# A change to a kernel

A Trainium2 kernel in raw Bass. Each change is traced through the code before it is run; then its result is given, and at the end why.

## The inputs

From the reference program:

~~~python
D_MODEL = 1024
BATCH = 1
SEQ = 256
DEPTH = 1
GRID_W = 64
MEM_LEN = 256
MEM_HEADS = 4
MEM_HEAD_DIM = 128
HEAD_DIM = 64
NA_HEADS = 8
NA_WIN_ROWS = 8
NA_WIN_COLS = 16
DIL_GROUPS = ((128, 1), (512, 4), (2048, 16))
DIL_HEADS_PER_GROUP = 4
DIL_HEADS = DIL_HEADS_PER_GROUP * len(DIL_GROUPS)
DIL_BLOCK = 128
T5_BUCKETS = 32
T5_MAX_DIST = 1024
N_EXPERTS = 32
TOP_K = 4
D_FF = D_MODEL
SWIGLU_ALPHA = 1.702
SWIGLU_LIMIT = 7.0
MOE_BLOCK = 128
RMS_EPS = 1e-6
NEG_INF = -1e30
N_BRANCH = 3
WIDTH_A = NA_HEADS * HEAD_DIM
WIDTH_B = DIL_HEADS * HEAD_DIM
WIDTH_B_OUT = DIL_HEADS_PER_GROUP * HEAD_DIM
WIDTH_C = MEM_HEADS * MEM_HEAD_DIM
IN_COLS = 3 * WIDTH_A + 3 * WIDTH_B + WIDTH_C + N_BRANCH * D_MODEL
kernel_name = "hybrid_gated_na_dilated_mem_moe_encoder"
_drawn_inputs = setup_inputs
def setup_inputs(seed: int = 0) -> dict:
    key = jax.random.key(seed)
    ks = jax.random.split(key, 24)
    f32 = jnp.float32
    nrm = lambda k, shape, s: jax.random.normal(k, shape, f32) * s
    L = DEPTH
    return {
        "x": nrm(ks[0], (BATCH, SEQ, D_MODEL), 1.0),
        "mem": nrm(ks[1], (BATCH, MEM_LEN, D_MODEL), 1.0),
        "attn_norm_g": 1.0 + nrm(ks[2], (L, D_MODEL), 0.02),
        "mem_norm_g": 1.0 + nrm(ks[3], (L, D_MODEL), 0.02),
        "w_in": nrm(ks[4], (L, D_MODEL, IN_COLS), D_MODEL ** -0.5),
        "w_mem_kv": nrm(ks[5], (L, D_MODEL, 2 * WIDTH_C), D_MODEL ** -0.5),
        "na_rpb": nrm(ks[6], (L, NA_HEADS, 2 * NA_WIN_ROWS - 1, 2 * NA_WIN_COLS - 1), 0.2),
        "t5_rel_bias": nrm(ks[7], (T5_BUCKETS, DIL_HEADS), 0.2),
        "w_branch_a": nrm(ks[8], (L, WIDTH_A, D_MODEL), WIDTH_A ** -0.5),
        "w_branch_b": nrm(ks[9], (L, WIDTH_B_OUT, D_MODEL), WIDTH_B_OUT ** -0.5),
        "w_branch_c": nrm(ks[10], (L, WIDTH_C, D_MODEL), WIDTH_C ** -0.5),
        "w_out": nrm(ks[11], (L, D_MODEL, D_MODEL), D_MODEL ** -0.5),
        "ffn_norm_g": 1.0 + nrm(ks[12], (L, D_MODEL), 0.02),
        "router_w": nrm(ks[13], (L, D_MODEL, N_EXPERTS), D_MODEL ** -0.5),
        "router_b": nrm(ks[14], (L, N_EXPERTS), 0.01),
        "expert_w_gate_up": nrm(ks[15], (L, N_EXPERTS, D_MODEL, 2 * D_FF), D_MODEL ** -0.5),
        "expert_b_gate_up": nrm(ks[16], (L, N_EXPERTS, 2 * D_FF), 0.02),
        "expert_w_down": nrm(ks[17], (L, N_EXPERTS, D_FF, D_MODEL), D_FF ** -0.5),
        "expert_b_down": nrm(ks[18], (L, N_EXPERTS, D_MODEL), 0.02),
        "final_norm_g": 1.0 + nrm(ks[19], (D_MODEL,), 0.02),
    }
def setup_inputs(seed=0):
    import zlib
    import numpy as np
    out = dict(_drawn_inputs(seed))
    spreads = {}
    factors = {'mem_norm_g': 5.021,
     'expert_b_gate_up': 5.124,
     'expert_b_down': 5.932,
     'final_norm_g': 8.055,
     'na_rpb': 2.867,
     't5_rel_bias': 6.426,
     'router_b': 3.416}
    for name, (base, spread) in spreads.items():
        noise = np.random.default_rng([zlib.crc32(name.encode()), seed]).standard_normal(out[name].shape)
        drawn = base * np.exp(spread * noise) if base else spread * noise
        out[name] = __import__('jax').numpy.asarray(drawn.astype(out[name].dtype))
    for name, factor in factors.items():
        out[name] = (out[name] * factor).astype(out[name].dtype)
    return out
~~~

## The kernel

This version passes the check below. Parts that the changes do not touch are left out, as marked.

~~~python
import math
from contextlib import ExitStack
import numpy as np
import concourse.bass as bass
from concourse import mybir
F32 = mybir.dt.float32
F32R = mybir.dt.float32r
I32 = mybir.dt.int32
ALU = mybir.AluOpType
ACT = mybir.ActivationFunctionType
AX_X = mybir.AxisListType.X
P = 128
D = 1024
KC = D // P
S = 256
T = S // P
MEM = 256
GRID_W, WIN_COLS, WIN_ROWS = 64, 16, 8
NA_HEADS, HD = 8, 64
DIL = (1, 4, 16)
DIL_WINDOW = (128, 512, 2048)
GROUP_HEADS = 4
DIL_HEADS = GROUP_HEADS * len(DIL)
MEM_HEADS, MEM_HD = 4, 128
T5_BUCKETS, T5_MAX_DIST = 32, 1024
EXPERTS, TOP_K = 32, 4
ALPHA, LIMIT, EPS = 1.702, 7.0, 1e-6
NEG = -1e30
SENTINEL = -3e38
REPLACED = -3.2e38
NO_SLOT = 4096.0
BLK = 64
CHUNK = 2048
RING = 16
FRONT_RING = 6
SPLIT_SLOT = 6
SCORE_SLOT = 10
FRONT_SLOT = 12
FRONT_WORK = 19200
IMAGES = 3
EXPERT_CHUNKS = 12
MAX_OVERFLOW = S * TOP_K // BLK
REL = 2 * S
IMG = 3 * P
SLOTS_W = 256
FRONT = ([("mem", i) for i in range(4)] + [("in", i) for i in (15, 16)] + [("in", i) for i in range(15)]
# ... lines 47 to 50 left out
NF = len(FRONT)
OUT0 = NF - 4
LAST_A, ONLY_B = FRONT.index(("branch_a", 1)), FRONT.index(("branch_b", 0))
PLAIN = [sum(not kind.startswith("branch") for kind, _ in FRONT[:i]) for i in range(NF + 1)]
MERGE_BANK = (6, 7, 2, 3)
UNITS = [("C", 0, 0), ("C", 1, 0)] + [("A", j, 0) for j in range(4)] + [("B", j, g) for j in range(2) for g in range(3)]
NU = len(UNITS)
OUTPUT_OF = [0, 1, 2, 3, 4, 5, 6, 6, 6, 7, 7, 7]
TURN_LAG, PV_LAG = 3, 4
STEP_AFTER = {6: 0, 7: 1, 10: 2, 11: 3, 12: 4, 13: 5, 18: 6, 19: 7, 20: 8, 22: 9, 23: 10, 24: 11, 27: 12, 28: 13, 29: 14,
              30: 15}
T5_STORE_AFTER = 11
STEP_SLOT = {s: i for i, s in STEP_AFTER.items()}
IMAGE_AFTER = {u: 9 if u < 2 + IMAGES else STEP_SLOT[u - IMAGES] + FRONT_RING for u in range(2, NU)}
EARLY_AFTER = {36: (0, 1), 37: (2, 3), 38: (4, 5)}
EARLY = 6
QK_DONE, QKV_DONE = {"C": 6, "A": 10, "B": 18}, {"C": 6, "A": 12, "B": 21}
QKT = {0: 0, 1: 2, 2: 4, 3: 6, 6: 8, 7: 10, 8: 12, 9: 14, 10: 16, 11: 18, 15: 20, 16: 22}
V_COL = {4: 0, 5: 256, 12: 512, 13: 768, 14: 1024}
Q_SCALE = {0: HD ** -0.5, 1: HD ** -0.5, 6: HD ** -0.5, 7: HD ** -0.5, 8: HD ** -0.5,
           15: MEM_HD ** -0.5, 16: MEM_HD ** -0.5}
GATE_BRANCH = {**{i: (0, i - 17) for i in range(17, 21)}, **{i: (1, i - 25) for i in range(25, 29)},
               **{i: (0, i - 21) for i in range(21, 25)}}
def image_rows(u):
    kind, j, g = UNITS[u]
    return 2 * j if kind == "A" else NA_HEADS + g * GROUP_HEADS + 2 * j
def unit_blocks(u):
    kind, j, g = UNITS[u]
    if kind == "A":
        return j, 4 + j, 128 * j
    b = g * 2 + j
    return 8 + b, 14 + b, 512 + 128 * b
PART_PAIRS = ((0, 0), (1, 0), (0, 1))
def output_blocks(o):
    kind, j, _ = UNITS[last_unit_of(o)]
    return {"C": (20 + 2 * j, 2), "A": (j, 1), "B": (16 + j, 1)}[kind]
def last_unit_of(o):
    return max(u for u in range(NU) if OUTPUT_OF[u] == o)
def build(nc, t):
# ... lines 90 to 95 left out
    b_gu = t["expert_b_gate_up"]
    na_rows = t["na_rows"]
    t5_scratch = nc.dram_tensor("t5_scratch", [DIL_HEADS, REL], F32, kind="Internal").ap()
    with ExitStack() as ctx:
        def sb(name, shape, dt=F32):
            return ctx.enter_context(nc.sbuf_tensor(name, shape, dt))
        def sem(name):
            return ctx.enter_context(nc.semaphore(name))
        ident = sb("ident", [P, P])
        earlier = sb("earlier", [P, P])
        ones = sb("ones", [P, P])
        na_mask = sb("na_mask", [P, GRID_W])
# ... lines 108 to 113 left out
        h_at = nc.sbuf_base - 2 * KC * S * 4
        rw = sb("router_w_sb", [P, KC, EXPERTS])
        rb = sb("router_b_sb", [P, EXPERTS])
        stack4 = sb("stack4", [P, EXPERTS])
        sumsq = sb("sumsq", [P, 4, T])
        rstd = sb("rstd", [P, 4, T])
        row_max = sb("row_max", [P, NU, 4])
        neg_max = sb("neg_max", [P, 8, 4])
# ... lines 122 to 126 left out
        FRONT0, MOE0 = FRONT_SLOT * CHUNK, RING * CHUNK
        arena = nc.alloc_sbuf_tensor_at("arena", [P, FRONT0 + FRONT_WORK], F32, offset=base)
        ring = arena[:, 0:RING * CHUNK].rearrange("p (r c) -> p r c", r=RING)
        def split_at(name, at, *dims):
            return nc.alloc_sbuf_tensor_at(name, [P, *dims], F32R, offset=base + 4 * at)
        def area(off, *dims):
            n = int(np.prod(dims))
            assert off + n <= FRONT0 + FRONT_WORK
            flat = arena[:, off:off + n]
            if len(dims) == 2:
                return flat.rearrange("p (a b) -> p a b", a=dims[0])
            if len(dims) == 3:
                return flat.rearrange("p (a b c) -> p a b c", a=dims[0], b=dims[1])
            if len(dims) == 4:
                return flat.rearrange("p (a b c d) -> p a b c d", a=dims[0], b=dims[1], c=dims[2])
            return flat
# ... lines 143 to 149 left out
        onehot = area(FRONT0 + 10496, REL)[0:T5_BUCKETS + 3, :]
# ... lines 151 to 158 left out
        mergedHL = split_at("merged_T_parts", RING * CHUNK, 2, KC, S)
        mHL = split_at("mem_T_parts", FRONT0 + 4352, 2, KC, MEM)
        XT = nc.alloc_sbuf_tensor_at("gathered_T", [P, 2, KC, 2 * BLK], F32, offset=h_at)
        place = [MOE0]
        def moe(*dims):
            at = place[0]
            place[0] += int(np.prod(dims))
            return area(at, *dims)
        brow = moe(2 * D)
        b_dn = moe(D)[0:EXPERTS, :]
        final_g = moe(D)
        iota = moe(D)
        x1T = area(place[0], KC, S)
        P_pair = moe(T, 2 * BLK)
        PW = moe(T, 2 * BLK)
        WT = moe(2, S)
        gate_c, up_c, sig = moe(512), moe(512), moe(512)
        aT = moe(4, P)
        y_sb = moe(512)
        logits, top8, replaced = moe(T, 40), moe(T, 8), moe(T, 40)
        mask, neg_top = moe(T, EXPERTS), moe(T)
        prob, prob_m, w_sum, w_inv, w_sel = moe(T, EXPERTS), moe(T, EXPERTS), moe(T), moe(T), moe(T, EXPERTS)
        keys = moe(T, EXPERTS + 4)
# ... lines 182 to 191 left out
        ps = ctx.enter_context(nc.psum_tensor("ps", [P, 8, 512], F32))
        landed = [sem(f"landed{i}") for i in range(RING)]
        first_in, t5_in_done, consts_in = sem("first_in"), sem("t5_in_done"), sem("consts_in")
# ... lines 195 to 197 left out
        image_in = [sem(f"image_in{i}") for i in range(IMAGES)]
        iota_in, b_dn_in, final_g_in = sem("iota_in"), sem("b_dn_in"), sem("final_g_in")
        branch_evac = sem("branch_evac")
        brow_in = [sem(f"brow_in{i}") for i in range(2)]
        out_saved = sem("out_saved")
        chunk_used = sem("chunk_used")
        gcols_ps, gcols_ok = sem("gcols_ps"), sem("gcols_ok")
# ... lines 205 to 220 left out
        merged_ready = sem("merged_ready")
# ... lines 222 to 228 left out
        gate_ready, gu_drained, sig_ready = sem("gate_ready"), sem("gu_drained"), sem("sig_ready")
# ... lines 230 to 236 left out
        def front_landed(eng, i):
            eng.wait_ge(landed[i % FRONT_RING], 16 * (i // FRONT_RING + 1))
        def ring_slot(c):
            return (c + SCORE_SLOT) % RING
        def front_fills(r):
            return len(range(r, NF, FRONT_RING)) if r < FRONT_RING else 0
        def bcast(ap, axis, n):
            dims = [list(d) for d in ap.ap]
            return bass.AP(ap.tensor, ap.offset, dims[:axis] + [[0, n]] + dims[axis:])
        def reversed_tiles(ap):
            dims = [list(d) for d in ap.ap]
            step, n = dims[-1]
            return bass.AP(ap.tensor, ap.offset + (P - 1) * step, dims[:-1] + [[P * step, n // P], [-step, P]])
        def output_parts(o):
            b, n = output_blocks(o)
            src = ps[:, 4 + o % 2, 0:n * S]
            if UNITS[last_unit_of(o)][0] == "C":
                return qkP[:, b:b + 2, :], mkP[:, b - 20:b - 18, :], src.rearrange("p (h q) -> p h q", h=2)
            low = b + (4 if b < 4 else 2)
            return (qkP[:, b, :].rearrange("p (t q) -> p t q", t=T), qkP[:, low, :].rearrange("p (t q) -> p t q", t=T),
                    reversed_tiles(src))
        @block.sync
        def _(sp):
            def load_weights(e, j, r):
                if j < KC:
                    src = w_gu[bass.ds(e, 1), :, j, :].rearrange("o p c -> (o p) c")
                    dst = ring[:, r, :]
                else:
                    src = w_dn[bass.ds(e, 1), :, 2 * (j - KC):2 * (j - KC) + 2, :].rearrange("o p k c -> (o p) k c")
                    dst = ring[:, r, :].rearrange("p (k c) -> p k c", k=2)
                sp.dma_start(dst, src).then_inc(landed[r], 16)
# ... lines 268 to 305 left out
                    rows, row = (na_rows, row) if row < NA_HEADS else (t5_scratch, row - NA_HEADS)
                    sp.dma_start(image[:, (u - 2) % IMAGES], bass.AP(rows.tensor, row * REL, [[1, P], [REL, 2], [1, IMG]])
                                 ).then_inc(image_in[(u - 2) % IMAGES], 16)
            def load_bias(e, bias_slot):
                sp.dma_start(brow[64 * bias_slot:64 * bias_slot + 1, :], b_gu[0, bass.ds(e, 1), :]
                             ).then_inc(brow_in[bias_slot], 16)
            def load_expert(e, c, bias_slot, wait_for):
                for j in range(EXPERT_CHUNKS):
                    r = ring_slot(c + j)
                    wait_for(j)
                    if j == 0:
                        load_bias(e, bias_slot)
                    load_weights(e, j, r)
            def first_lap(n):
                def wait_for(j):
                    c = EXPERT_CHUNKS * n + j
                    r = ring_slot(c)
                    if j == 0 and n >= 2:
                        sp.wait_ge(chunk_used, NF + EXPERT_CHUNKS * (n - 2) + 1)
                    if c >= RING:
                        sp.wait_ge(chunk_used, NF + c - RING + 1)
                    elif r < FRONT_RING:
                        sp.wait_ge(chunk_used, max(i for i in range(NF) if i % FRONT_RING == r) + 1)
                    elif r < SCORE_SLOT:
                        sp.wait_ge(chunk_used, NF)
                return wait_for
            sp.wait_ge(merged_ready, 4)
            sp.dma_start(iota, bass.AP(t["iota"].tensor, 0, [[0, P], [1, D]])).then_inc(iota_in, 16)
            for j in range(EARLY, EXPERT_CHUNKS):
                if j == EXPERT_CHUNKS - 1:
                    sp.wait_ge(chunk_used, NF)
                    sp.dma_start(b_dn, t["expert_b_down"].rearrange("l e c -> (l e) c")).then_inc(b_dn_in, 16)
                    load_bias(0, 0)
                first_lap(0)(j)
                load_weights(0, j, ring_slot(j))
            sp.dma_start(final_g, bass.AP(t["final_norm_g"].tensor, 0, [[0, P], [1, D]])).then_inc(final_g_in, 16)
            for e in range(1, 4):
                load_expert(e, EXPERT_CHUNKS * e, e % 2, first_lap(e))
            with sp.Fori(1, EXPERTS // 4) as it:
                for q in range(4):
                    def wait_for(j):
                        sp.wait_ge(chunk_used, it * (4 * EXPERT_CHUNKS) + (NF + EXPERT_CHUNKS * q + j - RING + 1))
                    load_expert(it * 4 + q, EXPERT_CHUNKS * q, q % 2, wait_for)
            sp.wait_ge(routed, 1)
            n_over = sp.value_load(ovf[0:1, MAX_OVERFLOW:MAX_OVERFLOW + 1], min_val=0, max_val=MAX_OVERFLOW)
            with sp.If(0 < n_over):
                with sp.Fori(0, MAX_OVERFLOW) as b:
                    with sp.If(b < n_over):
                        e_b = sp.value_load(ovf[0:1, bass.ds(b, 1)], min_val=0, max_val=EXPERTS - 1)
                        def wait_for(j):
                            sp.wait_ge(chunk_used, b * EXPERT_CHUNKS + (NF + EXPERT_CHUNKS * (EXPERTS - 1) + j + 1))
                        load_expert(e_b, 0, 0, wait_for)
            for tt in range(T):
                sp.wait_ge(final_ready, 2 * tt + 2)
                sp.dma_start(t["out"].rearrange("b (t p) d -> (b p) t d", p=P)[:, tt, :], final[:, tt, :]).then_inc(out_saved, 16)
            sp.wait_ge(out_saved, 32)
        @block.gpsimd
        def _(pool):
            pool.wait_ge(mem_in[1], 16)
            pool.dma_start(na_mask[:], t["na_mask"]).then_inc(consts_in, 16)
            pool.dma_start(earlier[:], t["earlier"]).then_inc(consts_in, 16)
            pool.dma_start(stack4[:], t["stack4"]).then_inc(consts_in, 16)
            pool.dma_start(rw[:], t["router_w"].rearrange("l (k p) e -> (l p) k e", p=P)).then_inc(consts_in, 16)
            pool.dma_start(rb[:], bass.AP(t["router_b"].tensor, 0, [[0, P], [1, EXPERTS]])).then_inc(consts_in, 16)
            for i in range(NF):
                front_landed(pool, i)
                for h in range(2):
                    half = slice(h * CHUNK // 2, (h + 1) * CHUNK // 2)
                    pool.wait_ge(high_ready, 2 * i + h + 1)
                    last = nc.gpsimd.tensor_tensor(wHL[:, i % 2, 1, half], ring[:, i % FRONT_RING, half],
                                                   wHL[:, i % 2, 0, half].bitcast(F32), ALU.subtract)
                last.then_inc(low_ready, 1)
            pool.wait_ge(rstd_ready, 1)
            for tt in range(T):
                last = nc.gpsimd.tensor_scalar(xn[:, tt, :], x[:, tt, :], rstd[:, 2, tt:tt + 1], None, ALU.mult)
            last.then_inc(normed, 1)
        @block.tensor
        def _(pe):
            def mm(out, lhsT, rhs, start, stop, **kw):
                return nc.tensor.matmul(out, lhsT, rhs, start=start, stop=stop, **kw)
            def turn(src, m, first_bank):
                pe.wait_ge(normed, m + 1)
                for k in range(KC):
                    for tt in range(T):
                        last = nc.tensor.transpose(ps[:, first_bank + k // 2, (k % 2) * S + tt * P:(k % 2) * S + (tt + 1) * P],
                                                   src[:, tt, k * P:(k + 1) * P], ident[:])
                    if k % 2:
                        last.then_inc(turned, 1)
# ... lines 394 to 450 left out
            def turn_x1(s):
                pe.wait_ge(front_evac, PLAIN[OUT0 + s + 1])
                for k in range(2):
                    for tt in range(T):
                        last = nc.tensor.transpose(ps[:, 2 + s, k * S + tt * P:k * S + (tt + 1) * P],
                                                   x[:, tt, (2 * s + k) * P:(2 * s + k + 1) * P], ident[:])
                last.then_inc(x1_turned, 1)
            def router_part(s):
                pe.wait_ge(x1T_dve if s % 2 else x1T_act, s // 2 + 1)
                for k in range(2):
                    last = mm(ps[32 * s:32 * s + EXPERTS, 6, 0:S], rw[:, 2 * s + k, :], x1T[:, 2 * s + k, :], k == 0, k == 1)
                return last
            def parts_of_chunk(i, a, k, kc):
                if a == 0 and k % (kc // 2) == 0:
                    pe.wait_ge(high_ready, 2 * i + 1 + k // (kc // 2))
                if a == 2 and k == 0:
                    pe.wait_ge(low_ready, i + 1)
            def turn_merged(q):
                pe.wait_ge(merged_ready, q + 1)
                for k in range(2):
                    for tt in range(T):
                        last = nc.tensor.transpose(ps[:, MERGE_BANK[q], k * S + tt * P:k * S + (tt + 1) * P],
                                                   xn[:, tt, (2 * q + k) * P:(2 * q + k + 1) * P], ident[:])
                last.then_inc(turned, 1)
# ... lines 475 to 540 left out
                if ONLY_B < i < OUT0:
                    turn_merged(i - ONLY_B - 1)
            turn_x1(3)
            pe.wait_ge(consts_in, 80)
            for c in range(4):
                last = router_part(c)
            last.then_inc(parts_ps, 1)
# ... lines 548 to 558 left out
            def gather_half(half, width, bank=3):
                for k in range(4):
                    for tt in range(T):
                        last = mm(ps[:, bank, k * P:k * P + width], xn[:, tt, (4 * half + k) * P:(4 * half + k + 1) * P],
                                  P_pair[:, tt, 0:width], tt == 0, tt == T - 1)
                last.then_inc(gathered, 1)
            def scatter(by_bank=None):
                for tt in range(T):
                    for hn in range(2):
                        if by_bank and tt + hn:
                            last.then_inc(by_bank, 1)
                        last = mm(ps[:, 4 + 2 * tt + hn, :], WT_of[0][64 * hn:64 * hn + 64, tt * P:(tt + 1) * P],
                                  y_sb[64 * hn:64 * hn + 64, :], False, False, skip_group_check=True)
                if by_bank:
                    last.then_inc(by_bank, 1)
            WT_of = [None]
            def bias_rows(n, bias_slot, bias_fill):
                pe.wait_ge(brow_in[bias_slot], bias_fill)
                pe.wait_ge(gu_drained, n + 1)
                for b in range(2):
                    for h in range(2):
                        mm(ps[64 * h:64 * h + 64, b, :], ones[64 * bias_slot:64 * bias_slot + 1, 0:BLK],
                           brow[64 * bias_slot:64 * bias_slot + 1, b * D + 512 * h:b * D + 512 * (h + 1)], True, False)
            def expert(n, c, fills, wt_slot, xt, xt_fill, gather, next_bias, wait_rows=None, one_wt=False):
                def slot(j):
                    return ring_slot(c + j)
                def chunk_landed(j):
                    pe.wait_ge(landed[slot(j)], (fills + ((c + j) // RING + 1 + front_fills(slot(j)))) * 16)
                if wait_rows:
                    wait_rows()
                for k in range(KC):
                    chunk_landed(k)
                    for b in range(2):
                        for h in range(2):
                            last = mm(ps[64 * h:64 * h + 64, b, :], xt[:, k, :],
                                      ring[:, slot(k), b * D + 512 * h:b * D + 512 * (h + 1)], False, k == KC - 1)
                    last.then_inc(chunk_used, 1)
                    if k == 3:
                        if WT_of[0] is not None:
                            pe.wait_ge(y_ready, n)
                        if one_wt:
                            scatter()
                        pe.wait_ge(PW_ready, n + 1)
                        for tt in range(T):
                            last = nc.tensor.transpose(ps[:, 3, tt * P:(tt + 1) * P], PW[:, tt, :], ident[:])
                        last.then_inc(WT_ps, 1)
                if WT_of[0] is None:
                    open_sums()
                elif not one_wt:
                    scatter()
                WT_of[0] = WT[:, wt_slot, :]
                gather()
                pe.wait_ge(act_ready, n + 1)
                for f in range(4):
                    last = nc.tensor.transpose(ps[:, 2, f * P:(f + 1) * P], sig[:, f * P:(f + 1) * P], ident[:])
                last.then_inc(aT_ps, 1)
                if next_bias:
                    next_bias()
                pe.wait_ge(aT_ready, n + 1)
                pe.wait_ge(XT_ready, xt_fill)
                for j in range(KC, EXPERT_CHUNKS):
                    chunk_landed(j)
                    for kk in range(2):
                        k = 2 * (j - KC) + kk
                        for hn in range(2):
                            last = mm(ps[64 * hn:64 * hn + 64, 3, :], aT[:, k % 4, BLK * (k // 4):BLK * (k // 4) + BLK],
                                      ring[:, slot(j), kk * D + 512 * hn:kk * D + 512 * (hn + 1)],
                                      k == 0, k == KC - 1)
                    last.then_inc(chunk_used, 1)
# ... lines 628 to 631 left out
            def open_sums():
                pe.wait_ge(wT_ok, 1)
                pe.wait_ge(b_dn_in, 16)
                for tt in range(T):
                    for hn in range(2):
                        mm(ps[:, 4 + 2 * tt + hn, :], wT_sel[:, tt * P:(tt + 1) * P], b_dn[:, 512 * hn:512 * (hn + 1)],
                           True, False, skip_group_check=True)
# ... lines 639 to 642 left out
            def four_experts(it, last_four=False):
                for q in range(4):
                    n = it * 4 + q
                    def gather():
                        pe.wait_ge(P_ready, it * 2 + (q // 2 + 2))
                        pe.wait_ge(WT_ready, n + 1)
                        gather_half(q % 2, 2 * BLK)
                    def wait_rows():
                        pe.wait_ge(XT_ready, n + 2)
                    def next_bias():
                        bias_rows(n + 1, (q + 1) % 2, (it * 2 + ((q + 1) // 2 + 1)) * 16)
                    expert(n, EXPERT_CHUNKS * q, it * 3, q % 2,
                           XT[:, q // 2, :, BLK * (q % 2):BLK * (q % 2) + BLK], n + 3, gather,
                           None if last_four and q == 3 else next_bias, None if q % 2 else wait_rows)
            bias_rows(0, 0, 16)
            four_experts(0)
            with pe.Fori(1, EXPERTS // 4 - 1) as it:
                four_experts(it)
            four_experts(EXPERTS // 4 - 1, True)
            n_over = pe.value_load(ovf[0:1, MAX_OVERFLOW:MAX_OVERFLOW + 1], min_val=0, max_val=MAX_OVERFLOW)
            with pe.If(0 < n_over):
                with pe.Fori(0, MAX_OVERFLOW) as b:
                    with pe.If(b < n_over):
# ... lines 666 to 670 left out
                            gather_half(half, BLK)
                        pe.wait_ge(XT_ready, b * 2 + (EXPERTS + 4))
                        WT_of[0] = WT[:, 1, :]
                        bias_rows(n, 0, (b + (EXPERTS // 2 + 1)) * 16)
                        expert(n, 0, b + EXPERTS * EXPERT_CHUNKS // RING, 1, XT[:, 0, :, 0:BLK], b * 2 + (EXPERTS + 4),
                               lambda: pe.wait_ge(WT_ready, n + 1), None, one_wt=True)
            pe.wait_ge(y_ready, EXPERTS)
            with pe.If(0 < n_over):
# ... lines 679 to 682 left out
        def _(act):
            def square_sums(src, junk, m, arrive=None):
                for tt in range(T):
                    if arrive:
                        act.wait_ge(arrive[tt], 16)
                    last = nc.scalar.activation(junk[:, tt, :], src[:, tt, :], ACT.Square, accum_out=sumsq[:, m, tt:tt + 1])
                last.then_inc(sq_done, 1)
                act.wait_ge(sq_done, m + 1)
                nc.scalar.activation(rstd[:, m, :], sumsq[:, m, :], ACT.Sqrt, scale=1.0 / D, bias=eps[:, 0:1]
                                     ).then_inc(std_ready, 1)
            def high_of_turned(parts, turn_no, gain, banks, first=0):
                for q, bank in enumerate(banks, first):
                    act.wait_ge(turned, 4 * turn_no + q + 1)
                    if gain is None:
                        last = nc.scalar.copy(parts[:, 0, 2 * q:2 * q + 2, :], ps[:, bank, :].rearrange("p (k t) -> p k t", k=2))
                    else:
                        for k in (2 * q, 2 * q + 1):
                            last = nc.scalar.mul(parts[:, 0, k, :], ps[:, bank, (k % 2) * S:(k % 2 + 1) * S],
                                                 g_cols[:, gain * KC + k:gain * KC + k + 1])
                    last.then_inc(h_high, 1)
            def high_part(i):
                front_landed(act, i)
                if i >= 2:
                    act.wait_ge(chunk_used, i - 1)
                for h in range(2):
                    half = slice(h * CHUNK // 2, (h + 1) * CHUNK // 2)
                    nc.scalar.copy(wHL[:, i % 2, 0, half], ring[:, i % FRONT_RING, half]).then_inc(high_ready, 1)
# ... lines 710 to 718 left out
            def exps(u):
                kind, j, g = UNITS[u]
                o = OUTPUT_OF[u]
                act.wait_ge(max_ready, o + 1)
                for hh in range(2):
                    for tt in range(T):
                        p = scores[:, u % 4, hh, tt, :]
                        last = nc.scalar.activation(p, p, ACT.Exp, bias=neg_max[:, o, 2 * hh + tt:2 * hh + tt + 1],
                                                    accum_out=exp_sum[:, u, 2 * hh + tt:2 * hh + tt + 1])
                last.then_inc(exp_done, 1)
# ... lines 729 to 793 left out
                    last.then_inc(x1T_act, 1)
            act.wait_ge(sums_ready, 1)
            nc.scalar.activation(rstd[:, 2, :], sumsq[:, 2, :], ACT.Sqrt, scale=1.0 / D, bias=eps[:, 0:1]).then_inc(std_ready, 1)
            act.wait_ge(top_ready, 1)
            for tt in range(T):
                last = nc.scalar.activation(prob[:, tt, :], logits[:, tt, 0:EXPERTS], ACT.Exp, bias=neg_top[:, tt:tt + 1])
            last.then_inc(probs_exp, 1)
            def move_gathered(half, xt, width, count_before, bank=3):
                act.wait_ge(gathered, count_before + 1)
                for k in range(4):
                    c = 4 * half + k
                    last = nc.scalar.mul(xt[:, c, 0:width], ps[:, bank, k * P:k * P + width],
                                         g_cols[:, 2 * KC + c:2 * KC + c + 1])
                last.then_inc(XT_ready, 1)
            for half in range(2):
                move_gathered(half, XT[:, 0], 2 * BLK, half, 3 - half)
            def expert(n, wt_slot, gathered_next):
                act.wait_ge(WT_ps, n + 2)
                nc.scalar.copy(WT[:, wt_slot, :], ps[:, 3, 0:S]).then_inc(WT_ready, 1)
                act.wait_ge(gate_ready, n + 1)
                nc.scalar.activation(sig, gate_c, ACT.Sigmoid, scale=ALPHA).then_inc(sig_ready, 1)
                gathered_next()
                act.wait_ge(chunk_used, NF + EXPERT_CHUNKS * (n + 1))
                nc.scalar.copy(y_sb, ps[:, 3, :]).then_inc(y_ready, 1)
# ... lines 818 to 843 left out
        def _(dve):
            vec = nc.vector
            links = [0]
            def link(i):
                links[0] += 1
                i.then_inc(dve_chain, 1)
                dve.wait_ge(dve_chain, links[0])
            def normalise(src, dst, m):
                dve.wait_ge(std_ready, m + 1)
                link(vec.reciprocal(rstd[:, m, :], rstd[:, m, :]))
                for tt in range(T):
                    last = vec.tensor_scalar(dst[:, tt, :], src[:, tt, :], rstd[:, m, tt:tt + 1], None, ALU.mult)
                last.then_inc(normed, 1)
# ... lines 857 to 869 left out
            def merge(y, gate_buf, lo, width, add):
                m, g = xn[:, :, lo:lo + width], gates[:, gate_buf, :, lo:lo + width]
                if not add:
                    return vec.tensor_tensor(m, g, y, ALU.mult)
                link(vec.tensor_tensor(g, g, y, ALU.mult))
                return vec.tensor_tensor(m, m, g, ALU.add)
# ... lines 876 to 890 left out
            for i, (kind, n) in enumerate(FRONT):
# ... lines 892 to 920 left out
                if i in STEP_AFTER:
                    s = STEP_AFTER[i]
                    if s < NU:
# ... lines 924 to 927 left out
                        if kind_u != "C":
                            b = (s - 2) % IMAGES
                            dve.wait_ge(image_in[b], 16 * ((s - 2) // IMAGES + 1))
                            if kind_u == "A":
                                dve.wait_ge(consts_in, 80)
                                im = image[:, b].rearrange("p h (r c) -> p (h r) c", c=GRID_W)
                                link(vec.tensor_tensor(im, im, bcast(na_mask[:], 1, 2 * IMG // GRID_W), ALU.add))
                        for tt in range(T):
# ... lines 936 to 1006 left out
            vec.tensor_copy(wT_sel, ps[0:EXPERTS, 1, 0:S]).then_inc(wT_ok, 1)
            def gather_matrix(col, width, slots):
                for tt in range(T):
                    last = vec.tensor_scalar(P_pair[:, tt, col:col + width], slots, keys_at[0][:, tt, keys_at[1]], None,
                                             ALU.is_equal)
                return last
            keys_at = [keys, slice(0, 1)]
            dve.wait_ge(iota_in, 16)
            gather_matrix(0, BLK, iota[:, 0:BLK])
            keys_at[1] = slice(1, 2)
            gather_matrix(BLK, BLK, iota[:, 0:BLK]).then_inc(P_ready, 1)
            link(vec.tensor_scalar(extra, count, float(BLK), None, ALU.is_gt))
            for lim in (2 * BLK, 3 * BLK):
                link(vec.tensor_scalar(tmp_a[:, 0, :], count, float(lim), None, ALU.is_gt))
                link(vec.tensor_tensor(extra, extra, tmp_a[:, 0, :], ALU.add))
# ... lines 1022 to 1030 left out
            link(vec.tensor_scalar(ovf_f, ovf_f, float(EXPERTS - 1), None, ALU.min))
            link(vec.tensor_copy(ovf[:, 0:MAX_OVERFLOW], ovf_f))
            vec.tensor_copy(ovf[:, MAX_OVERFLOW:], ends[:, EXPERTS - 1:EXPERTS]).then_inc(routed, 1)
            def expert(n, key_tile, slots, e):
                dve.wait_ge(WT_ps, n + 1)
                for tt in range(T):
                    last = vec.tensor_scalar(PW[:, tt, :].rearrange("p (a s) -> p a s", a=2), bcast(slots, 1, 2),
                                             key_tile[:, tt, e], w_sel[:, tt, e], ALU.is_equal, ALU.mult)
                last.then_inc(PW_ready, 1)
                dve.wait_ge(chunk_used, NF + EXPERT_CHUNKS * n + KC)
                vec.tensor_scalar(gate_c, ps[:, 0, :], LIMIT, None, ALU.min).then_inc(gate_ready, 1)
                vec.tensor_scalar(up_c, ps[:, 1, :], -LIMIT, LIMIT, ALU.max, ALU.min).then_inc(gu_drained, 1)
                dve.wait_ge(gate_ready, n + 1)
                dve.wait_ge(gu_drained, n + 2)
                vec.scalar_tensor_tensor(up_c, up_c, 1.0, gate_c, ALU.add, ALU.mult).then_inc(prod_ready, 1)
                dve.wait_ge(prod_ready, n + 1)
                dve.wait_ge(sig_ready, n + 1)
                vec.tensor_tensor(sig, up_c, sig, ALU.mult).then_inc(act_ready, 1)
                dve.wait_ge(aT_ps, n + 1)
                vec.tensor_copy(aT, ps[:, 2, :].rearrange("p (f s) -> p f s", f=4)).then_inc(aT_ready, 1)
            with dve.Fori(0, EXPERTS // 4) as it:
                for q in range(4):
# ... lines 1053 to 1056 left out
                            keys_at[1] = bass.ds(n + (2 + a), 1)
                            last = gather_matrix(BLK * a, BLK, iota[:, 0:BLK])
                        last.then_inc(P_ready, 1)
                    expert(n, keys, iota[:, 0:BLK], bass.ds(n, 1))
            dve.wait_ge(routed, 1)
            n_over = dve.value_load(ovf[0:1, MAX_OVERFLOW:MAX_OVERFLOW + 1], min_val=0, max_val=MAX_OVERFLOW)
            with dve.If(0 < n_over):
                with dve.Fori(0, MAX_OVERFLOW) as b:
                    with dve.If(b < n_over):
                        e_b = dve.value_load(ovf[0:1, bass.ds(b, 1)], min_val=0, max_val=EXPERTS - 1)
                        slots = iota[:, bass.ds(b * BLK, BLK)]
                        dve.wait_ge(gathered, b * 2 + (EXPERTS + 2))
                        keys_at[0], keys_at[1] = okeys, bass.ds(e_b, 1)
                        gather_matrix(0, BLK, slots).then_inc(P_ready, 1)
                        expert(b + EXPERTS, okeys, slots, bass.ds(e_b, 1))
            for b in range(2 * T):
                tt, cols = b // 2, slice(512 * (b % 2), 512 * (b % 2) + 512)
                dve.wait_ge(sums_done, b + 1)
# ... lines 1075 to 1083 left out
def t5_bucket(rel):
    half = T5_BUCKETS // 2
    exact = half // 2
    n = np.abs(rel)
    large = exact + (np.log(np.maximum(n, 1).astype(np.float32) / exact) / math.log(T5_MAX_DIST / exact)
                     * (half - exact)).astype(np.int32)
    return np.where(rel > 0, half, 0) + np.where(n < exact, n, np.minimum(large, half - 1))
def constants():
    rel = np.arange(REL) - (S - 1)
    onehot = np.zeros((T5_BUCKETS + 3, REL), np.float32)
    onehot[t5_bucket(rel), np.arange(REL)] = 1.0
# ... lines 1095 to 1097 left out
    group = np.zeros((3, DIL_HEADS), np.float32)
# ... lines 1099 to 1101 left out
    start = np.clip(col - WIN_COLS // 2, 0, GRID_W - WIN_COLS)
    ok = (col[None] >= start[:, None]) & (col[None] < start[:, None] + WIN_COLS)
    na_mask = np.tile(np.where(ok, 0.0, NEG).astype(np.float32), (P // GRID_W, 1))[::-1].copy()
    return {"bucket_onehot": onehot, "group_of_head": group, "na_mask": na_mask, "ident": np.eye(P, dtype=np.float32),
            "stack4": np.tile(np.eye(EXPERTS, dtype=np.float32), (4, 1)),
            "earlier": np.triu(np.ones((P, P), np.float32), 1), "iota": np.arange(D, dtype=np.float32)}
_DIRECT = ["x", "mem", "w_in", "w_mem_kv", "t5_rel_bias", "w_branch_a", "w_branch_b", "w_branch_c", "w_out", "router_w",
           "router_b", "expert_w_gate_up", "expert_b_gate_up", "expert_w_down", "expert_b_down", "final_norm_g"]
def kernel(**inputs):
# ... lines 1111 to 1123 left out
    t = {n: nc.dram_tensor(f"in_{n}", a.shape, mybir.dt.from_np(a.dtype), kind="ExternalInput").ap()
         for n, a in arrays.items()}
    t["out"] = nc.dram_tensor("out_0", (1, S, D), F32, kind="ExternalOutput").ap()
# ... lines 1127 to 1130 left out
~~~

## The check

Each version is built for the chip and then run in the instruction-level simulator with its race detector on. The run must end, and the outputs must be finite and agree with the reference within bounds. A version can fail by a data race, a semaphore race, a deadlock, NaN or inf, wrong values, a read of memory that it has not written, or a refusal by the build. The simulator fills memory that was never written with NaN and refuses most reads of bytes that still belong to an earlier tile.

## Change 1, to the kernel above

~~~diff
--- before.py
+++ after.py
@@ -115,6 +115,7 @@
         rw = sb("router_w_sb", [P, KC, EXPERTS])
         rb = sb("router_b_sb", [P, EXPERTS])
         stack4 = sb("stack4", [P, EXPERTS])
+        pick_raw = sb("pick_raw", [P, 2, EXPERTS + 1])
         sumsq = sb("sumsq", [P, 4, T])
         rstd = sb("rstd", [P, 4, T])
         row_max = sb("row_max", [P, NU, 4])
@@ -159,22 +160,26 @@
         mergedHL = split_at("merged_T_parts", RING * CHUNK, 2, KC, S)
         mHL = split_at("mem_T_parts", FRONT0 + 4352, 2, KC, MEM)
         XT = nc.alloc_sbuf_tensor_at("gathered_T", [P, 2, KC, 2 * BLK], F32, offset=h_at)
+        bias_raw = nc.alloc_sbuf_tensor_at("bias_raw", [P, 2, 512], F32, offset=h_at + 4 * 2 * KC * 2 * BLK)
+        bias_parts = nc.alloc_sbuf_tensor_at("bias_parts", [P, 2, 512], F32R, offset=h_at + 4 * (2 * KC * 2 * BLK + 2 * 512))
         place = [MOE0]
         def moe(*dims):
             at = place[0]
             place[0] += int(np.prod(dims))
             return area(at, *dims)
-        brow = moe(2 * D)
+        pick = split_at("pick", place[0], 2, 2 * BLK)
+        moe(2 * 2 * BLK)
         b_dn = moe(D)[0:EXPERTS, :]
         final_g = moe(D)
+        sig, y_sb = moe(512), moe(512)
+        place[0] = MOE0 + 2 * KC * S
         iota = moe(D)
         x1T = area(place[0], KC, S)
         P_pair = moe(T, 2 * BLK)
         PW = moe(T, 2 * BLK)
         WT = moe(2, S)
-        gate_c, up_c, sig = moe(512), moe(512), moe(512)
+        gate_c, up_c = moe(512), moe(512)
         aT = moe(4, P)
-        y_sb = moe(512)
         logits, top8, replaced = moe(T, 40), moe(T, 8), moe(T, 40)
         mask, neg_top = moe(T, EXPERTS), moe(T)
         prob, prob_m, w_sum, w_inv, w_sel = moe(T, EXPERTS), moe(T, EXPERTS), moe(T), moe(T), moe(T, EXPERTS)
@@ -198,7 +203,7 @@
         image_in = [sem(f"image_in{i}") for i in range(IMAGES)]
         iota_in, b_dn_in, final_g_in = sem("iota_in"), sem("b_dn_in"), sem("final_g_in")
         branch_evac = sem("branch_evac")
-        brow_in = [sem(f"brow_in{i}") for i in range(2)]
+        bias_in, bias_high, bias_ready, pick_ready = sem("bias_in"), sem("bias_high"), sem("bias_ready"), sem("pick_ready")
         out_saved = sem("out_saved")
         chunk_used = sem("chunk_used")
         gcols_ps, gcols_ok = sem("gcols_ps"), sem("gcols_ok")
@@ -306,22 +311,21 @@
                     rows, row = (na_rows, row) if row < NA_HEADS else (t5_scratch, row - NA_HEADS)
                     sp.dma_start(image[:, (u - 2) % IMAGES], bass.AP(rows.tensor, row * REL, [[1, P], [REL, 2], [1, IMG]])
                                  ).then_inc(image_in[(u - 2) % IMAGES], 16)
-            def load_bias(e, bias_slot):
-                sp.dma_start(brow[64 * bias_slot:64 * bias_slot + 1, :], b_gu[0, bass.ds(e, 1), :]
-                             ).then_inc(brow_in[bias_slot], 16)
-            def load_expert(e, c, bias_slot, wait_for):
+            def load_bias():
+                for part in range(2):
+                    for h in range(2):
+                        row = EXPERTS * (2 * part + h)
+                        sp.dma_start(bias_raw[row:row + EXPERTS], b_gu[0].rearrange("e (b h c) -> h e b c", b=2, h=2)[h]
+                                     ).then_inc(bias_in, 16)
+            def load_expert(e, c, wait_for):
                 for j in range(EXPERT_CHUNKS):
                     r = ring_slot(c + j)
                     wait_for(j)
-                    if j == 0:
-                        load_bias(e, bias_slot)
                     load_weights(e, j, r)
             def first_lap(n):
                 def wait_for(j):
                     c = EXPERT_CHUNKS * n + j
                     r = ring_slot(c)
-                    if j == 0 and n >= 2:
-                        sp.wait_ge(chunk_used, NF + EXPERT_CHUNKS * (n - 2) + 1)
                     if c >= RING:
                         sp.wait_ge(chunk_used, NF + c - RING + 1)
                     elif r < FRONT_RING:
@@ -335,17 +339,19 @@
                 if j == EXPERT_CHUNKS - 1:
                     sp.wait_ge(chunk_used, NF)
                     sp.dma_start(b_dn, t["expert_b_down"].rearrange("l e c -> (l e) c")).then_inc(b_dn_in, 16)
-                    load_bias(0, 0)
                 first_lap(0)(j)
+                if j == 8:
+                    sp.wait_ge(chunk_used, OUT0)
+                    load_bias()
                 load_weights(0, j, ring_slot(j))
             sp.dma_start(final_g, bass.AP(t["final_norm_g"].tensor, 0, [[0, P], [1, D]])).then_inc(final_g_in, 16)
             for e in range(1, 4):
-                load_expert(e, EXPERT_CHUNKS * e, e % 2, first_lap(e))
+                load_expert(e, EXPERT_CHUNKS * e, first_lap(e))
             with sp.Fori(1, EXPERTS // 4) as it:
                 for q in range(4):
                     def wait_for(j):
                         sp.wait_ge(chunk_used, it * (4 * EXPERT_CHUNKS) + (NF + EXPERT_CHUNKS * q + j - RING + 1))
-                    load_expert(it * 4 + q, EXPERT_CHUNKS * q, q % 2, wait_for)
+                    load_expert(it * 4 + q, EXPERT_CHUNKS * q, wait_for)
             sp.wait_ge(routed, 1)
             n_over = sp.value_load(ovf[0:1, MAX_OVERFLOW:MAX_OVERFLOW + 1], min_val=0, max_val=MAX_OVERFLOW)
             with sp.If(0 < n_over):
@@ -354,7 +360,7 @@
                         e_b = sp.value_load(ovf[0:1, bass.ds(b, 1)], min_val=0, max_val=EXPERTS - 1)
                         def wait_for(j):
                             sp.wait_ge(chunk_used, b * EXPERT_CHUNKS + (NF + EXPERT_CHUNKS * (EXPERTS - 1) + j + 1))
-                        load_expert(e_b, 0, 0, wait_for)
+                        load_expert(e_b, 0, wait_for)
             for tt in range(T):
                 sp.wait_ge(final_ready, 2 * tt + 2)
                 sp.dma_start(t["out"].rearrange("b (t p) d -> (b p) t d", p=P)[:, tt, :], final[:, tt, :]).then_inc(out_saved, 16)
@@ -365,6 +371,7 @@
             pool.dma_start(na_mask[:], t["na_mask"]).then_inc(consts_in, 16)
             pool.dma_start(earlier[:], t["earlier"]).then_inc(consts_in, 16)
             pool.dma_start(stack4[:], t["stack4"]).then_inc(consts_in, 16)
+            pool.dma_start(pick_raw[:], t["pick"]).then_inc(consts_in, 16)
             pool.dma_start(rw[:], t["router_w"].rearrange("l (k p) e -> (l p) k e", p=P)).then_inc(consts_in, 16)
             pool.dma_start(rb[:], bass.AP(t["router_b"].tensor, 0, [[0, P], [1, EXPERTS]])).then_inc(consts_in, 16)
             for i in range(NF):
@@ -541,7 +548,7 @@
                 if ONLY_B < i < OUT0:
                     turn_merged(i - ONLY_B - 1)
             turn_x1(3)
-            pe.wait_ge(consts_in, 80)
+            pe.wait_ge(consts_in, 96)
             for c in range(4):
                 last = router_part(c)
             last.then_inc(parts_ps, 1)
@@ -572,13 +579,9 @@
                 if by_bank:
                     last.then_inc(by_bank, 1)
             WT_of = [None]
-            def bias_rows(n, bias_slot, bias_fill):
-                pe.wait_ge(brow_in[bias_slot], bias_fill)
-                pe.wait_ge(gu_drained, n + 1)
+            def bias_rows(pick_slot, first=True):
                 for b in range(2):
-                    for h in range(2):
-                        mm(ps[64 * h:64 * h + 64, b, :], ones[64 * bias_slot:64 * bias_slot + 1, 0:BLK],
-                           brow[64 * bias_slot:64 * bias_slot + 1, b * D + 512 * h:b * D + 512 * (h + 1)], True, False)
+                    mm(ps[:, b, :], pick[:, pick_slot, :], bias_parts[:, b, :], first, False, skip_group_check=True)
             def expert(n, c, fills, wt_slot, xt, xt_fill, gather, next_bias, wait_rows=None, one_wt=False):
                 def slot(j):
                     return ring_slot(c + j)
@@ -591,9 +594,14 @@
                     for b in range(2):
                         for h in range(2):
                             last = mm(ps[64 * h:64 * h + 64, b, :], xt[:, k, :],
-                                      ring[:, slot(k), b * D + 512 * h:b * D + 512 * (h + 1)], False, k == KC - 1)
+                                      ring[:, slot(k), b * D + 512 * h:b * D + 512 * (h + 1)], WT_of[0] is None and k == 0,
+                                      k == KC - 1, skip_group_check=True)
                     last.then_inc(chunk_used, 1)
                     if k == 3:
+                        if WT_of[0] is None:
+                            pe.wait_ge(bias_ready, 1)
+                            pe.wait_ge(pick_ready, 1)
+                            bias_rows(0, False)
                         if WT_of[0] is not None:
                             pe.wait_ge(y_ready, n)
                         if one_wt:
@@ -650,15 +658,14 @@
                     def wait_rows():
                         pe.wait_ge(XT_ready, n + 2)
                     def next_bias():
-                        bias_rows(n + 1, (q + 1) % 2, (it * 2 + ((q + 1) // 2 + 1)) * 16)
+                        pe.wait_ge(gu_drained, n + 2)
+                        pe.wait_ge(pick_ready, n + 2)
+                        bias_rows((q + 1) % 2)
                     expert(n, EXPERT_CHUNKS * q, it * 3, q % 2,
                            XT[:, q // 2, :, BLK * (q % 2):BLK * (q % 2) + BLK], n + 3, gather,
                            None if last_four and q == 3 else next_bias, None if q % 2 else wait_rows)
-            bias_rows(0, 0, 16)
-            four_experts(0)
-            with pe.Fori(1, EXPERTS // 4 - 1) as it:
-                four_experts(it)
-            four_experts(EXPERTS // 4 - 1, True)
+            for it in range(EXPERTS // 4):
+                four_experts(it, it == EXPERTS // 4 - 1)
             n_over = pe.value_load(ovf[0:1, MAX_OVERFLOW:MAX_OVERFLOW + 1], min_val=0, max_val=MAX_OVERFLOW)
             with pe.If(0 < n_over):
                 with pe.Fori(0, MAX_OVERFLOW) as b:
@@ -671,7 +678,9 @@
                             gather_half(half, BLK)
                         pe.wait_ge(XT_ready, b * 2 + (EXPERTS + 4))
                         WT_of[0] = WT[:, 1, :]
-                        bias_rows(n, 0, (b + (EXPERTS // 2 + 1)) * 16)
+                        pe.wait_ge(pick_ready, b + (EXPERTS + 2))
+                        pe.wait_ge(gu_drained, n + 1)
+                        bias_rows(1)
                         expert(n, 0, b + EXPERTS * EXPERT_CHUNKS // RING, 1, XT[:, 0, :, 0:BLK], b * 2 + (EXPERTS + 4),
                                lambda: pe.wait_ge(WT_ready, n + 1), None, one_wt=True)
             pe.wait_ge(y_ready, EXPERTS)
@@ -794,6 +803,8 @@
                     last.then_inc(x1T_act, 1)
             act.wait_ge(sums_ready, 1)
             nc.scalar.activation(rstd[:, 2, :], sumsq[:, 2, :], ACT.Sqrt, scale=1.0 / D, bias=eps[:, 0:1]).then_inc(std_ready, 1)
+            act.wait_ge(bias_in, 64)
+            nc.scalar.copy(bias_parts[:], bias_raw[:]).then_inc(bias_high, 1)
             act.wait_ge(top_ready, 1)
             for tt in range(T):
                 last = nc.scalar.activation(prob[:, tt, :], logits[:, tt, 0:EXPERTS], ACT.Exp, bias=neg_top[:, tt:tt + 1])
@@ -929,7 +940,7 @@
                             b = (s - 2) % IMAGES
                             dve.wait_ge(image_in[b], 16 * ((s - 2) // IMAGES + 1))
                             if kind_u == "A":
-                                dve.wait_ge(consts_in, 80)
+                                dve.wait_ge(consts_in, 96)
                                 im = image[:, b].rearrange("p h (r c) -> p (h r) c", c=GRID_W)
                                 link(vec.tensor_tensor(im, im, bcast(na_mask[:], 1, 2 * IMG // GRID_W), ALU.add))
                         for tt in range(T):
@@ -1015,6 +1026,10 @@
             gather_matrix(0, BLK, iota[:, 0:BLK])
             keys_at[1] = slice(1, 2)
             gather_matrix(BLK, BLK, iota[:, 0:BLK]).then_inc(P_ready, 1)
+            dve.wait_ge(bias_high, 1)
+            lows = slice(2 * EXPERTS, 4 * EXPERTS)
+            vec.tensor_copy(pick[:, 0, :].rearrange("p (h s) -> p h s", h=2), bcast(pick_raw[:, :, 0], 2, BLK)).then_inc(pick_ready, 1)
+            vec.tensor_tensor(bias_parts[lows], bias_raw[lows], bias_parts[lows].bitcast(F32), ALU.subtract).then_inc(bias_ready, 1)
             link(vec.tensor_scalar(extra, count, float(BLK), None, ALU.is_gt))
             for lim in (2 * BLK, 3 * BLK):
                 link(vec.tensor_scalar(tmp_a[:, 0, :], count, float(lim), None, ALU.is_gt))
@@ -1031,12 +1046,17 @@
             link(vec.tensor_scalar(ovf_f, ovf_f, float(EXPERTS - 1), None, ALU.min))
             link(vec.tensor_copy(ovf[:, 0:MAX_OVERFLOW], ovf_f))
             vec.tensor_copy(ovf[:, MAX_OVERFLOW:], ends[:, EXPERTS - 1:EXPERTS]).then_inc(routed, 1)
-            def expert(n, key_tile, slots, e):
+            def pick_rows(pick_slot, e):
+                vec.tensor_copy(pick[:, pick_slot, :].rearrange("p (h s) -> p h s", h=2),
+                                bcast(pick_raw[:, :, bass.ds(e, 1)].rearrange("p h o -> p (h o)"), 2, BLK)).then_inc(pick_ready, 1)
+            def expert(n, key_tile, slots, e, pick_next=None):
                 dve.wait_ge(WT_ps, n + 1)
                 for tt in range(T):
                     last = vec.tensor_scalar(PW[:, tt, :].rearrange("p (a s) -> p a s", a=2), bcast(slots, 1, 2),
                                              key_tile[:, tt, e], w_sel[:, tt, e], ALU.is_equal, ALU.mult)
                 last.then_inc(PW_ready, 1)
+                if pick_next is not None:
+                    pick_rows(pick_next, n + 1)
                 dve.wait_ge(chunk_used, NF + EXPERT_CHUNKS * n + KC)
                 vec.tensor_scalar(gate_c, ps[:, 0, :], LIMIT, None, ALU.min).then_inc(gate_ready, 1)
                 vec.tensor_scalar(up_c, ps[:, 1, :], -LIMIT, LIMIT, ALU.max, ALU.min).then_inc(gu_drained, 1)
@@ -1057,7 +1077,7 @@
                             keys_at[1] = bass.ds(n + (2 + a), 1)
                             last = gather_matrix(BLK * a, BLK, iota[:, 0:BLK])
                         last.then_inc(P_ready, 1)
-                    expert(n, keys, iota[:, 0:BLK], bass.ds(n, 1))
+                    expert(n, keys, iota[:, 0:BLK], bass.ds(n, 1), (q + 1) % 2)
             dve.wait_ge(routed, 1)
             n_over = dve.value_load(ovf[0:1, MAX_OVERFLOW:MAX_OVERFLOW + 1], min_val=0, max_val=MAX_OVERFLOW)
             with dve.If(0 < n_over):
@@ -1068,6 +1088,7 @@
                         dve.wait_ge(gathered, b * 2 + (EXPERTS + 2))
                         keys_at[0], keys_at[1] = okeys, bass.ds(e_b, 1)
                         gather_matrix(0, BLK, slots).then_inc(P_ready, 1)
+                        pick_rows(1, e_b)
                         expert(b + EXPERTS, okeys, slots, bass.ds(e_b, 1))
             for b in range(2 * T):
                 tt, cols = b // 2, slice(512 * (b % 2), 512 * (b % 2) + 512)
@@ -1102,7 +1123,10 @@
     start = np.clip(col - WIN_COLS // 2, 0, GRID_W - WIN_COLS)
     ok = (col[None] >= start[:, None]) & (col[None] < start[:, None] + WIN_COLS)
     na_mask = np.tile(np.where(ok, 0.0, NEG).astype(np.float32), (P // GRID_W, 1))[::-1].copy()
-    return {"bucket_onehot": onehot, "group_of_head": group, "na_mask": na_mask, "ident": np.eye(P, dtype=np.float32),
+    pick = np.zeros((2, 2, EXPERTS, 2, EXPERTS + 1), np.float32)
+    for h in range(2):
+        pick[:, h, np.arange(EXPERTS), h, np.arange(EXPERTS)] = 1.0
+    return {"pick": pick.reshape(P, 2, EXPERTS + 1), "bucket_onehot": onehot, "group_of_head": group, "na_mask": na_mask, "ident": np.eye(P, dtype=np.float32),
             "stack4": np.tile(np.eye(EXPERTS, dtype=np.float32), (4, 1)),
             "earlier": np.triu(np.ones((P, P), np.float32), 1), "iota": np.arange(D, dtype=np.float32)}
 _DIRECT = ["x", "mem", "w_in", "w_mem_kv", "t5_rel_bias", "w_branch_a", "w_branch_b", "w_branch_c", "w_out", "router_w",
~~~

### Trace

1. The diff by hunk.
 - `pick_raw` [128, 2, 33] F32 is added after `stack4`: 264 bytes per partition.
 - `bias_raw` and `bias_parts` are placed at `h_at` behind `XT`. `brow` goes and `pick` (F32R, 256 words) comes. `sig` and `y_sb` move below `iota`.
 - `brow_in` is replaced by `bias_in`, `bias_high`, `bias_ready`, `pick_ready`.
 - SP: one `load_bias()` of four DMAs at j == 8; per-expert bias loads and their wait go.
 - Pool: a sixth constant DMA. `consts_in` waits become 96 on PE and DVE.
 - PE: `bias_rows` becomes two matmuls over 128 partitions in banks 0 and 1. Expert 0 starts with its weights and adds bias at k == 3. The Fori is unrolled.
 - ACT: copy into `bias_parts`.
 - DVE: first `pick`, low parts, `pick_rows` per expert and per overflow block.
 - `constants()`: new `pick` array.

2. Layout in words.
 - The second half of the h region: `h_at` was taken as base minus 2·8·256·4 bytes, so it spans 4096 words. `XT` takes 2·8·128 = 2048, `bias_raw` 1024 and `bias_parts` 1024, which is exactly 4096. `h_at` is computed before `pick_raw` is allocated, so it does not shift relative to the h tile.
 - The MOE area: `pick` 0–256, `b_dn` 256–1280, `final_g` 1280–2304, `sig` 2304–2816, `y_sb` 2816–3328. That is under 4096, where `iota` stays.
 - `x1T` covers 5120–7168; `P_pair` 256 + `PW` 256 + `WT` 512 + `gate_c` 512 + `up_c` 512 make the same 2048. `aT` then starts at 7168 and `logits` at 7680, so neither meets `x1T`.

3. Do the moved tiles overwrite live front data? `mergedHL` holds words 0–4096 until the w_out chunks finish. `b_dn` is loaded after `sp.wait_ge(chunk_used, NF)` and `final_g` later on SP. `pick` is written by DVE after the routing chain that starts from `parts_ps`, which PE raises after its front loop. `sig` and `y_sb` are first written behind `gate_ready` and `chunk_used` of expert 0. All are behind the last merged read. `logits` moves onto words that held `aT` and `y_sb`. The front tiles there are in left-out lines; `iota` and `x1T` already claim neighbouring words after the merges, and DVE writes `logits` later still. No printed line shows a conflict.

4. Is the h tile dead when the bias lands? SP at j == 8 waits `chunk_used >= OUT0`, so every chunk before w_out has been consumed; the remaining four use `mergedHL`. The `"in"`, gate and branch chunks are all before OUT0. That closes both the DMA and, through `bias_in`, the ACT copy.

5. Bias DMA shapes. Source `b_gu[0]` [32, 2048] viewed `h e b c` and indexed by h gives [32, 2, 512], column b·1024 + h·512 + c. This equals the old `b * D + 512 * h`. Destination rows are 32·(2·part + h): 0, 32, 64, 96. Four DMAs give 64, and ACT waits 64, the full total, so intermediate counts do not matter.

6. Values. `pick_raw[row, h', e']` is 1 where the row's h and e match, for both parts. `pick[:, slot, 64h'+s]` copies column e. The product per output row is high[e, h', b] from rows 0–63 plus low from rows 64–127. `bias_parts[64:128]` is `bias_raw` minus high, with both SBUF inputs starting at partition 64, so the quadrant rule is met. Column 32 is all zero for e = 32 after expert 31, so `n + 1` = 32 stays in bounds.

7. Are the new operands legal? PE reads F32R tiles written as F32R by ACT and DVE, as with `wHL`. `bcast(pick_raw[:, :, 0], 2, BLK)` gives [128, 2, 64] with a zero step on the last dim. The `"p h o -> p (h o)"` merge has o of size 1; the code already merges a size-1 `o` in `load_weights`, though there it leads. Register offsets inside `bcast` already occur with `slots`. How the builder treats a trailing size-1 dim is not shown.

8. PSUM accumulation for n = 0. At k = 0 each (b, h) matmul has start True on bank b, partitions 64h to 64h+63, so two quadrants each. The Trainium skill's PSUM page says `first_mm` clears bits only in the bank and quadrants written, so h = 1 does not undo h = 0. At k = 3 the bias matmul, start False, adds over all 128 partitions where the bits are set. For n ≥ 1 the bias starts the group over 128 partitions and weights add, because `WT_of[0]` is set. Values are right on both paths.

9. Removed PE wait `gu_drained >= 1` before expert 0. Can expert 0 overwrite bank 0 or 1 while DVE reads it? DVE's last printed read there is `vec.tensor_copy(wT_sel, ps[0:EXPERTS, 1, 0:S])`. Expert 0 first runs `wait_rows`: `XT_ready >= 2`, raised by ACT after both gathers, which consume `P_pair`. `P_pair` is written by DVE after that copy, and DVE is strict FIFO. So the copy is behind the wait, provided the left-out first gather waits `P_ready`, as its operand demands. The first `gu_drained` increment is in left-out lines; whether DVE reads banks 0 or 1 after that gather matrix is not printed.

10. `pick_ready` counts. Initial 1; expert n adds one to n + 2, expert 31 to 33; block b gives 34 + b. PE waits 1, n + 2, and b + 34. All meet exactly.

11. Overwriting `pick`. DVE in expert n writes slot (n+1)%2 after `WT_ps >= n + 1`. ACT waits `n + 2` for expert n's transposes, so n + 1 is expert n−1's. The slot's last reader is the bias of n−1. For n = 1, that bias is at k == 3 of expert 0, written before the transposes. For n = 16, bias 15 was issued in expert 14. The skill's TensorE page says matmuls complete in program order, so both reads are done. For overflow, slot 1's former reader is expert 31 or block b−1, and DVE passed its `chunk_used` wait at k = 7 already.

12. Deadlock on the new chain? PE at k == 3 of expert 0 needs `bias_ready`; DVE needs `bias_high`; ACT needs `bias_in`, which needs only OUT0 chunks. DVE raises `P_ready` before waiting `bias_high`, and ACT's copy precedes `top_ready`, needing nothing from experts. DVE's `pick_rows` follows `PW_ready` (in an overflow block, `P_ready`) and waits nothing new. No cycle.

13. Other counts. Six Pool DMAs give 96, matching both printed waits. Unrolled `it` makes `fills = it * 3` plain integers with the same targets. The deleted SP wait guarded only `brow`; chunk slots keep `c - RING + 1`. The old `bias_fill` waits go with their DMAs.

14. Weighing. No printed line gives a certain fault. The riskiest new access is expert 0's start into banks 0 and 1 without `gu_drained`; `pe.wait_ge(XT_ready, n + 2)` in `wait_rows` covers the printed DVE read. Second is the size-1 merge in `pick_rows`. The forecast is a pass, with a race in banks 0 or 1 as the leading alternative.

Verdict before the run: it passes the check (chance of passing: 76 in 100).

### Result

The version passed the check. It also gave the right result on a Trainium2 chip.

## Why change 1 passed

A near version failed with a data race:

~~~text
RaceCondition: Single-core race (core 0)
WRITE(arena_49) without proper synchronization with prior op READ(merged_T_parts_53) which is PE instruction #1950, but this WRITE is only synchronized with PE instructions through #1938. The current op is SDMA packets on HWDGE queue of SP (qSPDynamicHW) engines 0,1,2,3,4,5,6,7,8,9,10,11,12,13,14,15 (#67 on engine 0).
Prior Instruction I-3274 :  PE Matmult out=[dt.float32@ps_set+512:[[4096, 128], [1, 256]]] in=[dt.float32r@w_parts_50_set+256:[[8192, 128], [1, 256]], dt.float32r@merged_T_parts_53_set+2304:[[4096, 128], [1, 128]]] start_tensor_calc=False stop_tensor_calc=False tile_size=(128, 128) tile_position=(0, 0) 
[cut]
~~~

From that version to this one:

~~~diff
--- before.py
+++ after.py
@@ -172,4 +172,6 @@
         b_dn = moe(D)[0:EXPERTS, :]
         final_g = moe(D)
+        sig, y_sb = moe(512), moe(512)
+        place[0] = MOE0 + 2 * KC * S
         iota = moe(D)
         x1T = area(place[0], KC, S)
@@ -177,7 +179,6 @@
         PW = moe(T, 2 * BLK)
         WT = moe(2, S)
-        gate_c, up_c, sig = moe(512), moe(512), moe(512)
+        gate_c, up_c = moe(512), moe(512)
         aT = moe(4, P)
-        y_sb = moe(512)
         logits, top8, replaced = moe(T, 40), moe(T, 8), moe(T, 40)
         mask, neg_top = moe(T, EXPERTS), moe(T)
~~~

`mergedHL` occupies `2*KC*S` = 4096 words from `RING * CHUNK`, the address of `MOE0`. SP loads `iota` straight after `sp.wait_ge(merged_ready, 4)`, while the w_out products may still be reading `mergedHL`. So `iota` must lie beyond word 4096.

Previously `brow` (2048), `b_dn` (1024) and `final_g` (1024) filled exactly 4096 words. Replacing `brow` with 256 words for `pick` would put `iota` at 2304 to 3328, inside `mergedHL`. The line `place[0] = MOE0 + 2 * KC * S` keeps it at 4096 to 5120.

The near version lacked that line. Its message names a PE read of `merged_T_parts_53_set+2304`, exactly where `iota` would begin, and an SP write to `arena_49` ordered with PE only through #1938, before #1950. The writer is the `iota` DMA, the only printed SP load that the diff moves: ring loads lie below `MOE0`, `b_dn` waits `chunk_used` of NF, and `final_g` follows it.

The tiles now below 4096 come later: `pick` behind the routing chain that starts from `parts_ps`, `b_dn` and `final_g` behind the NF wait, `sig` behind `gate_ready`, `y_sb` behind `chunk_used`. The rule comes from the message and the code: a write needs a wait covering another engine's earlier read of the same bytes.

The trace in hindsight. The forecast was right. Step 2's word count, with `iota` at 4096, and step 3 closed the overlap, though neither noted how early `iota` is loaded; step 14 ranked banks 0 and 1 as the main risk instead.

Step 3, "logits moves onto words that held aT and y_sb": `logits` has 80 words, 7680 to 7760, all in the old `aT` (7680 to 8192); the old `y_sb` began at 8192. Step 12, "needs only OUT0 chunks": the bias DMAs also stand behind `merged_ready` of 4 and `first_lap(0)(8)` on ring slot 2; there is still no cycle.

Steps 3, 4 and 9 rested partly on left-out lines. The run settles the trailing size-1 merge and the bank doubt for these inputs.

To carry over. When a buffer in a bump-allocated area shrinks, recompute the address of every later buffer and check the wait of its first writer against whatever older tile lies there, especially for a load issued early such as `iota`.
